# A change to a kernel

A Trainium2 kernel in Tile for eight cores. Each change is traced through the code before it is run; then its result is given, and at the end why.

## The inputs

From the reference program:

~~~python
D_MODEL = 2048
BATCH = 1
SEQ = 256
DEPTH = 2
HEAD_DIM = 128
N_HEADS_TOTAL = D_MODEL // HEAD_DIM
N_HEADS_C = N_HEADS_TOTAL // 4
N_HEADS_A = (N_HEADS_TOTAL - N_HEADS_C) // 2
N_HEADS_B = N_HEADS_TOTAL - N_HEADS_C - N_HEADS_A
DIFF_QK_DIM = HEAD_DIM // 2
WIDTH_A = N_HEADS_A * HEAD_DIM
WIDTH_B = N_HEADS_B * HEAD_DIM
WIDTH_C = N_HEADS_C * HEAD_DIM
MIX_WIDTH = WIDTH_A + WIDTH_B + WIDTH_C
IN_COLS = 3 * WIDTH_A + 3 * WIDTH_B + 2 * WIDTH_C
DILATION_PATTERNS = ((128, 1), (512, 4), (2048, 16))
BLK = 128
CHUNK = 128
ROPE_THETA = 500000.0
ROPE_FRACTION = 4
FFN_DIM = 5632
CONV_WIDTH = 3
EPS = 1e-6
kernel_name = "hybrid_dilated_diff_sgu_convffn"
_first_inputs = setup_float32
_narrow_inputs = setup_float32
~~~

The reference program's inputs, by name, type and shape, before any split over the cores:

~~~text
x: bfloat16 [1, 256, 2048]
norm_mix: bfloat16 [2, 2048]
w_in: bfloat16 [2, 2048, 5632]
lambda_q1: bfloat16 [2, 64]
lambda_k1: bfloat16 [2, 64]
lambda_q2: bfloat16 [2, 64]
lambda_k2: bfloat16 [2, 64]
diff_subln: bfloat16 [2, 128]
sgu_ln_g: bfloat16 [2, 512]
sgu_ln_b: bfloat16 [2, 512]
sgu_w: bfloat16 [2, 4, 128, 128]
sgu_b: bfloat16 [2, 4, 128]
w_out: bfloat16 [2, 2048, 2048]
norm_ffn: bfloat16 [2, 2048]
w_up: bfloat16 [2, 2048, 11264]
conv_w: bfloat16 [2, 3, 11264]
conv_b: bfloat16 [2, 11264]
w_down: bfloat16 [2, 5632, 2048]
norm_final: bfloat16 [2048]
~~~

## The kernel

This version passes the check below.

~~~python
import math
import numpy as np
import concourse.bass as bass
from concourse import mybir
ALU = mybir.AluOpType
AF = mybir.ActivationFunctionType
AX = mybir.AxisListType
BF = mybir.dt.bfloat16
F32 = mybir.dt.float32
P = 128
NC = 8
D = 2048
S = 256
KT = D // P
FSH = 704
UPW = 1472
FFN = 5632
EPS = 1e-6
NEG = -1e30
ALL = ("core_a", "core_b", "hbm")
def input_shard_spec():
    return {
        "w_out": (None, None, ALL),
        "w_down": (None, ALL, None),
        "norm_ffn": (None, ALL),
        "norm_final": (ALL,),
    }
def _tables():
    def rope(head_dim):
        rd = head_dim // 4
        inv = 1.0 / (500000.0 ** (np.arange(0, rd, 2, dtype=np.float64) / rd))
        ang = np.arange(S, dtype=np.float64)[:, None] * inv[None, :]
        return np.cos(ang).T, np.sin(ang).T
    cos = np.ones((2, P, S), np.float32)
    sin = np.zeros((2, P, S), np.float32)
    perm = np.zeros((2, P, P), np.float32)
    for kind, hd, starts in ((0, 128, (0,)), (1, 64, (0, 64))):
        c, s = rope(hd)
        n = c.shape[0]
        for st in starts:
            cos[kind, st : st + n] = c
            cos[kind, st + n : st + 2 * n] = c
            sin[kind, st : st + n] = s
            sin[kind, st + n : st + 2 * n] = s
            for i in range(n):
                perm[kind, st + n + i, st + i] = -1.0
                perm[kind, st + i, st + n + i] = 1.0
    q = np.arange(S)[:, None]
    k = np.arange(S)[None, :]
    d = q - k
    cnt = ((d >= 0) & (d <= 128)).astype(np.float64)
    cnt += (d >= 0) & (d % 4 == 0) & (d // 4 <= 128)
    cnt += (d >= 0) & (d % 16 == 0) & (d // 16 <= 128)
    full = np.full((2, S, S), NEG, np.float64)
    full[0][cnt > 0] = np.log(cnt[cnt > 0])
    full[1][d >= 0] = 0.0
    mask = -np.concatenate([full[:, :P, :P], full[:, P:, :]], axis=2)
    flags = np.zeros((NC, P, 8), np.float32)
    for r in range(NC):
        if r < 3:
            flags[r, :, 0] = -(128.0**-0.5)
        elif r < 6:
            flags[r, :64, 0] = -(64.0**-0.5)
            flags[r, 64:, 1] = -(64.0**-0.5)
            flags[r, :, 2] = 1.0
        else:
            flags[r, :, 4] = 1.0
        flags[r, :, 3] = 1.0 - flags[r, :, 2]
        flags[r, :, 6] = 128.0**0.5 * flags[r, :, 2]
        flags[r, :, 5] = 1.0 - flags[r, :, 4]
    kinds = [0, 0, 0, 1, 1, 1, 1, 1]
    trig = np.concatenate([cos, sin, perm], axis=2)[kinds]
    return trig.astype(np.float32), mask[kinds].astype(np.float32), flags
def kernel(tc, ins, outs):
    import ml_dtypes
    nc = tc.nc
    V, A, G, T, SY = nc.vector, nc.scalar, nc.gpsimd, nc.tensor, nc.sync
    trig_np, mask_np, flags_np = _tables()
    bf_np = ml_dtypes.bfloat16
    d_trig = nc.inline_tensor(trig_np.astype(bf_np), name="ctrig")
    d_mask = nc.inline_tensor(mask_np, name="cmask")
    d_flag = nc.inline_tensor(flags_np, name="cflag")
    d_id = nc.inline_tensor(np.eye(P, dtype=np.float32).astype(bf_np), name="cid")
    d_tri = nc.inline_tensor(np.triu(np.ones((P, P), np.float32)), name="ctri")
    out = outs[0]
    lam_init = [0.8 - 0.6 * math.exp(-0.3 * l) for l in range(2)]
    ps_ = SY.partition_id()
    pa_ = A.partition_id()
    pg_ = G.partition_id()
    with (
        tc.tile_pool(name="wts", bufs=1) as wts,
        tc.tile_pool(name="cst", bufs=1) as cst,
        tc.tile_pool(name="net", bufs=1) as net,
        tc.tile_pool(name="act", bufs=2) as act,
        tc.tile_pool(name="pacc", bufs=3, space=bass.MemoryType.PSUM) as pacc,
        tc.tile_pool(name="psc", bufs=1, space=bass.MemoryType.PSUM) as psc,
        tc.tile_pool(name="pmi", bufs=3, space=bass.MemoryType.PSUM) as pmi,
    ):
        xtt = wts.tile([P, 2, D], BF, tag="wup", name="xtt")
        xt = [xtt[:, h] for h in range(2)]
        for h in range(2):
            SY.dma_start(out=xt[h], in_=ins["x"][0, h * P : (h + 1) * P, :])
        ident = cst.tile([P, P], BF, name="ident")
        A.dma_start(out=ident[:], in_=d_id[:, :])
        g0r = cst.tile([16, P], BF, name="g0r")
        A.dma_start(out=g0r[:], in_=ins["norm_mix"][0].rearrange("(k p) -> k p", p=P))
        trig = cst.tile([P, 2 * S + P], BF, name="trig")
        A.dma_start(out=trig[:], in_=d_trig[bass.ds(pa_, 1)].rearrange("a p c -> (a p) c"))
        flag = cst.tile([P, 8], F32, name="flag")
        A.dma_start(out=flag[:], in_=d_flag[bass.ds(pa_, 1)].rearrange("a p c -> (a p) c"))
        xo = cst.tile([P, 2, 256], BF, name="xo")
        A.dma_start(out=xo[:], in_=ins["x"][0].rearrange("(h p) c -> p h c", p=P)[:, :, bass.ds(pa_ * 256, 256)])
        mask = cst.tile([P, 3 * P], F32, name="mask")
        A.dma_start(out=mask[:], in_=d_mask[bass.ds(pa_, 1)].rearrange("a p c -> (a p) c"))
        tri = cst.tile([P, P], F32, name="tri")
        G.dma_start(out=tri[:], in_=d_tri[:, :])
        w_in = [[None] * 3 for _ in range(2)]
        w_out, w_up, w_dn = [None] * 2, [None] * 2, [None] * 2
        qoff = ps_ * 256 + (ps_ // 3) * 1536
        koff = qoff + 768 - (ps_ // 6) * 768
        voff = qoff + 1536 - (ps_ // 6) * 1024
        why = "the core index is in range(8)"
        qoff, koff, voff = (
            nc.s_assert_within(SY.snap(v), 0, 5632 - 256, skip_runtime_bounds_check_because=why) for v in (qoff, koff, voff)
        )
        bulk = []
        def after(d, *others):
            for o in others:
                tc.add_manual_dep(
                    d.ins, o.ins.name,
                    mybir.DependencyInfo(mybir.DependencyClass.Sync, mybir.DependencyReason.DATA),
                    reason="bound the bulk loads in flight",
                )
        def pull(out, in_, gate=None):
            d = SY.dma_start(out=out, in_=in_)
            if len(bulk) >= 3 + 6:
                after(d, bulk[-3])
            if gate is not None:
                after(d, gate)
            bulk.append(d)
        def load_in(l):
            for j, off in ((2, voff), (0, qoff), (1, koff)):
                t = wts.tile([P, KT, 256], BF, name=f"win{j}")
                src = ins["w_in"][l].rearrange("(k p) c -> p k c", p=P)
                for c in range(2):
                    pull(out=t[:, c * 8 : c * 8 + 8, :], in_=src[:, c * 8 : c * 8 + 8, bass.ds(off, 256)])
                w_in[l][j] = t
        def load_out(l):
            t = wts.tile([P, KT, 256], BF, name="wout")
            for c in range(2):
                pull(out=t[:, c * 8 : c * 8 + 8], in_=ins["w_out"][l].rearrange("(k p) c -> p k c", p=P)[:, c * 8 : c * 8 + 8])
            w_out[l] = t
        def load_up(l, lo, hi, gate=None, extra=()):
            if lo == 0:
                w_up[l] = wts.tile([P, KT, UPW], BF, tag="wup", name="wup")
            t = w_up[l]
            src = ins["w_up"][l].rearrange("(k p) c -> p k c", p=P)
            extra = list(extra)
            for i in range(lo, hi):
                c, g = i // 2, i % 2
                pull(
                    out=t[:, 2 * c : 2 * c + 2, g * 768 : g * 768 + FSH],
                    in_=src[:, 2 * c : 2 * c + 2, bass.ds(ps_ * FSH + g * FFN, FSH)],
                    gate=gate if i == lo else None,
                )
                if extra:
                    extra.pop(0)()
        def fold_up(l):
            t = w_up[l]
            for c in range(2):
                G.tensor_copy(out=t[:, 8 * c : 8 * c + 8, FSH : FSH + 64], in_=t[:, 8 * c : 8 * c + 8, UPW - 64 : UPW])
        wdn = wts.tile([P, 6, D], BF, name="wdn")
        G.memset(wdn[64:128, 5, :], 0.0)
        def load_dn(l, gate=None):
            for k in range(5):
                pull(out=wdn[:, k, :], in_=ins["w_down"][l][k * P : (k + 1) * P, :], gate=gate if k == 0 else None)
            pull(out=wdn[0:64, 5, :], in_=ins["w_down"][l][640:704, :])
        load_in(0)
        CV = 0
        rows1 = cst.tile([32, P], BF, name="rows1")
        G.memset(rows1[:], 0.0)
        rows = cst.tile([P, P], BF, name="rows")
        G.memset(rows[:], 0.0)
        lamr = cst.tile([P, 4, 2, 64], BF, name="lamr")
        sgw = cst.tile([P, 2, 2, P], BF, name="sgw")
        sgb = cst.tile([1, 2, 2, P], BF, name="sgb")
        coff = (pg_ // 7) * 2
        for l in range(2):
            G.dma_start(out=sgw[:, l], in_=ins["sgu_w"][l][bass.ds(coff, 2)].rearrange("g i j -> i g j"))
        G.dma_start(out=sgb[:], in_=ins["sgu_b"][:, bass.ds(coff, 2), :].unsqueeze(0))
        G.dma_start(out=rows1[0:2, :], in_=ins["diff_subln"][:, :])
        G.dma_start(out=rows1[2:6, :], in_=ins["sgu_ln_g"][:, bass.ds(coff * 128, 256)].rearrange("l (m p) -> l m p", p=P))
        G.dma_start(out=rows1[6:10, :], in_=ins["sgu_ln_b"][:, bass.ds(coff * 128, 256)].rearrange("l (m p) -> l m p", p=P))
        for i, n in enumerate(("lambda_q1", "lambda_k1", "lambda_q2", "lambda_k2")):
            G.dma_start(out=lamr[:, i], in_=ins[n][:, :].unsqueeze(0).broadcast_to([P, 2, 64]))
        small = []
        def srow(out, in_):
            small.append(lambda: SY.dma_start(out=out, in_=in_))
        srow(rows[88:92, :], ins["norm_ffn"].rearrange("l (m p) -> l m p", p=P))
        srow(rows[92:94, :], ins["norm_mix"][1][bass.ds(ps_ * 256, 256)].rearrange("(m p) -> m p", p=P))
        srow(rows[94:96, :], ins["norm_final"][:].rearrange("(m p) -> m p", p=P))
        for g in range(2):
            o = ps_ * FSH + g * FFN
            srow(rows[CV + 40 * g : CV + 40 * g + 30, :], ins["conv_w"][:, :, bass.ds(o, 640)].rearrange("l k (t p) -> (l k) t p", p=P))
            srow(rows[CV + 40 * g + 30 : CV + 40 * g + 40, :], ins["conv_b"][:, bass.ds(o, 640)].rearrange("l (t p) -> l t p", p=P))
            srow(rows[CV + 80 : CV + 86, 64 * g : 64 * g + 64], ins["conv_w"][:, :, bass.ds(o + 640, 64)].rearrange("l k p -> (l k) p"))
            srow(rows[CV + 86 : CV + 88, 64 * g : 64 * g + 64], ins["conv_b"][:, bass.ds(o + 640, 64)])
        def ccol(l, j, t):
            if t == 5:
                return CV + (80 + l * 3 + j if j < 3 else 86 + l)
            g, t = (0, t) if t < 5 else (1, t - 6)
            return CV + 40 * g + ((l * 3 + j) * 5 + t if j < 3 else 30 + l * 5 + t)
        load_out(0)
        ones = cst.tile([P, P], F32, name="ones")
        V.memset(ones[:], 1.0)
        onesb = cst.tile([P, P], BF, name="onesb")
        V.memset(onesb[:], 1.0)
        mhalf = cst.tile([P, 2], F32, name="mhalf")
        V.memset(mhalf[:], -0.5)
        gxf = [net.tile([P, NC * 258], BF, name=f"gx0{h}") for h in range(2)]
        gxa = [t[:, 0 : NC * 256].rearrange("p (r a f) -> p r a f", r=NC, a=2) for t in gxf]
        gxb = [net.tile([P, NC, 2, P], BF, name=f"gx1{h}")[:] for h in range(2)]
        gx = [[gxa, gxb]] * 2
        sq = [[[net.tile([P, NC, 1], F32, name=f"sq{l}{j}{h}") for h in range(2)] for j in range(2)] for l in range(2)]
        fin = [t[:].rearrange("p (r f) -> p r f", r=NC) for t in gxf]
        mixall = [[net.tile([P, NC, 2, P], BF, name=f"mx{h}") for h in range(2)]] * 2
        stat = [[net.tile([P, NC, 2], F32, name=f"st{l}{h}") for h in range(2)] for l in range(2)]
        rso = mixall
        rsi = [[net.tile([P, 16, P], BF, name=f"rsi{h}") for h in range(2)]] * 2
        outsb = [t[:] for t in gxf] + gxb + [t[:] for a in sq for b in a for t in b]
        outsb += [t[:] for t in mixall[0]] + [t[:] for a in stat for t in a]
        with tc.collective(
            replica_groups=[list(range(8))],
            shared_outs=outsb,
            sems=40,
        ) as cc:
            nsem = [0]
            def gather(dst, src):
                s = cc.sems[nsem[0]]
                nsem[0] += 1
                pat = "R p f -> S p R f" if len(src.shape) == 2 else "R p a f -> S p R a f"
                inc = cc.remote_dma_broadcast_einops(dst, src, remote_sem=s, repeat=pat)
                cc.wait_inc(s, inc, acquire=[dst])
            def rscatter(dst, src):
                s = cc.sems[nsem[0]]
                nsem[0] += 1
                inc = cc.remote_dma_broadcast_einops(dst, src, remote_sem=s, rearrange="R p S f -> S p R f")
                cc.wait_inc(s, inc, acquire=[dst])
            g0p = pmi.tile([P, 16], BF, name="mi")
            T.transpose(g0p[:], g0r[:], ident[0:16, 0:16])
            g0 = cst.tile([P, 16], F32, name="g0")
            V.tensor_copy(out=g0[:], in_=g0p[:])
            gx0 = [gx[0][0][h].rearrange("p r a f -> p (r a) f") for h in range(2)]
            xs = [cst.tile([P, 2, P], F32, name=f"xs{h}") for h in range(2)]
            ssq0 = [cst.tile([P, 1], F32, name=f"ssq0{h}") for h in range(2)]
            for h in range(2):
                A.activation(rsi[0][h][:].rearrange("p c f -> p (c f)"), xt[h], AF.Square, scale=D**-0.5, accum_out=ssq0[h][:])
                for c in range(4):
                    tp = pmi.tile([P, 4, P], BF, name="mi")
                    for i in range(4):
                        k = c * 4 + i
                        T.transpose(tp[:, i], xt[h][:, k * P : (k + 1) * P], ident[:])
                    V.tensor_tensor(out=gx0[h][:, c * 4 : c * 4 + 4], in0=tp[:], in1=g0[:, c * 4 : c * 4 + 4].unsqueeze(2).broadcast_to([P, 4, P]), op=ALU.mult)
            def own_x():
                for h in range(2):
                    tp = pmi.tile([P, 2, P], BF, name="mi")
                    for i in range(2):
                        T.transpose(tp[:, i], xo[:, h, i * P : (i + 1) * P], ident[:])
                    V.tensor_copy(out=xs[h][:], in_=tp[:])
            cols = cst.tile([P, P], F32, name="cols")
            cols1 = cst.tile([P, 32], F32, name="cols1")
            nlam = cst.tile([P, 2], F32, name="nlam")
            geff = cst.tile([P, 2], F32, name="geff")
            lng = cst.tile([P, 2, 2], F32, name="lng")
            wmT = [cst.tile([P, 2, P], BF, name=f"wmT{l}") for l in range(2)]
            BT = [cst.tile([P, 2, P], F32, name=f"BT{l}") for l in range(2)]
            def setup_cols():
                cp = pmi.tile([P, P], BF, name="mi")
                T.transpose(cp[:], rows[:], ident[:])
                V.tensor_copy(out=cols[:], in_=cp[:])
                V.tensor_scalar(out=cols[:, CV + 40 : CV + 80], in0=cols[:, CV + 40 : CV + 80], scalar1=0.5, scalar2=None, op0=ALU.mult)
                V.tensor_scalar(out=cols[64:128, CV + 80 : CV + 88], in0=cols[64:128, CV + 80 : CV + 88], scalar1=0.5, scalar2=None, op0=ALU.mult)
            def setup_lam():
                cp = pmi.tile([P, 32], BF, name="mi")
                T.transpose(cp[:], rows1[:], ident[0:32, 0:32])
                V.tensor_copy(out=cols1[:], in_=cp[:])
                lp = cst.tile([P, 2, 2, 64], F32, name="lp")
                V.tensor_tensor(out=lp[:], in0=lamr[:, 0::2], in1=lamr[:, 1::2], op=ALU.mult)
                ls = cst.tile([P, 2, 2], F32, name="ls")
                V.tensor_reduce(out=ls[:], in_=lp[:], axis=AX.X, op=ALU.add)
                le = cst.tile([P, 2, 2], F32, name="le")
                A.activation(le[:], ls[:], AF.Exp)
                for l in range(2):
                    V.tensor_sub(out=nlam[:, l : l + 1], in0=le[:, 1, l : l + 1], in1=le[:, 0, l : l + 1])
                    V.tensor_scalar(out=nlam[:, l : l + 1], in0=nlam[:, l : l + 1], scalar1=-lam_init[l], scalar2=flag[:, 2:3], op0=ALU.add, op1=ALU.mult)
                    V.tensor_scalar(out=geff[:, l : l + 1], in0=cols1[:, l : 1 + l], scalar1=1.0 - lam_init[l], scalar2=flag[:, 2:3], op0=ALU.mult, op1=ALU.mult)
                    V.tensor_scalar(out=geff[:, l : l + 1], in0=geff[:, l : l + 1], scalar1=flag[:, 3:4], scalar2=flag[:, 5:6], op0=ALU.add, op1=ALU.mult)
                    V.tensor_scalar(out=lng[:, l], in0=cols1[:, 2 + 2 * l : 4 + 2 * l], scalar1=flag[:, 4:5], scalar2=None, op0=ALU.mult)
            def setup_sgu(l):
                wp_ = pmi.tile([P, 2, P], BF, name="mi")
                for s in range(2):
                    T.transpose(wp_[:, s], sgw[:, l, s], ident[:])
                V.tensor_tensor(out=wmT[l][:], in0=wp_[:], in1=tri[:].unsqueeze(1).broadcast_to([P, 2, P]), op=ALU.mult)
                ra = pmi.tile([P, 2, 2, P], F32, name="mi")
                T.matmul(ra[:, 0], onesb[:], wmT[l][:], start=True, stop=True)
                T.matmul(ra[:, 1], onesb[0:1, :], sgb[:, l], start=True, stop=True)
                rb = cst.tile([P, 2, P], F32, name="rb")
                for s in range(2):
                    V.tensor_scalar(out=rb[:, s], in0=ra[:, 0, s], scalar1=cols1[:, 6 + 2 * l + s : 7 + 2 * l + s], scalar2=None, op0=ALU.mult)
                V.tensor_tensor(out=rb[:], in0=rb[:], in1=ra[:, 1], op=ALU.add)
                V.tensor_scalar(out=BT[l][:], in0=rb[:], scalar1=flag[:, 4:5], scalar2=None, op0=ALU.mult)
            def rsqrt(out, x, eps):
                if eps is not None:
                    G.tensor_scalar(out=out, in0=x, scalar1=eps, scalar2=None, op0=ALU.add)
                    x = out
                G.tensor_tensor(out=out, in0=x, in1=mhalf[:, 0 : x.shape[1]], op=ALU.pow)
            def rstd_of(ms, eps=EPS):
                r = act.tile([P, 1], F32, name="rr", bufs=4)
                rsqrt(r[:], ms, eps)
                return r
            def bcast(r):
                dg = act.tile([P, P], F32, name="dg")
                V.tensor_scalar(out=dg[:], in0=ident[:], scalar1=r[:], scalar2=None, op0=ALU.mult)
                pr = pmi.tile([P, P], F32, name="mi")
                T.matmul(pr[:], ones[:], dg[:], start=True, stop=True)
                R = act.tile([P, P], F32, name="R", bufs=4)
                V.tensor_copy(out=R[:], in_=pr[:])
                return R
            def rstd_from(sqt):
                tot = act.tile([P, 1], F32, name="tot")
                V.tensor_reduce(out=tot[:], in_=sqt.rearrange("p r o -> p o r"), axis=AX.X, op=ALU.add)
                return rstd_of(tot[:], None)
            kT = [cst.tile([P, 2, S], BF, name="kT")] * 2
            vS = [cst.tile([P, 2, 256], BF, name="vS")] * 2
            ub = [cst.tile([P, 11, S + 2], BF, name=f"ub{l}") for l in range(1)] * 2
            V.memset(ub[0][:, :, 0:2], 0.0)
            hb = [cst.tile([P, 6, P], BF, name=f"hb{h}") for h in range(2)]
            for h in range(2):
                V.memset(hb[h][64:128, 5], 0.0)
            def sumsq(h):
                x2 = act.tile([P, 2, P], BF, name="x2")
                A.activation(x2[:], xs[h][:], AF.Square)
                pq = pmi.tile([P, 1], F32, name="mi")
                for m in range(2):
                    T.matmul(pq[:], x2[:, m], onesb[:, 0:1], start=(m == 0), stop=(m == 1))
                return pq
            def scaled(h, gcol):
                g = act.tile([P, 2, P], BF, name="gxs")
                for m in range(2):
                    V.tensor_scalar(out=g[:, m], in0=xs[h][:, m], scalar1=cols[:, gcol + m : gcol + m + 1], scalar2=None, op0=ALU.mult)
                return g
            def send_x(h, gcol, dst, dsq):
                g = scaled(h, gcol)
                gather(dst, g[:])
                pq = sumsq(h)
                sqs = act.tile([P, 1], F32, name="sqs")
                V.tensor_scalar(out=sqs[:], in0=pq[:], scalar1=1.0 / D, scalar2=EPS / NC, op0=ALU.mult, op1=ALU.add)
                gather(dsq[:], sqs[:])
            def xk(l, j, h, k):
                return gx[l][j][h][:, k // 2, k % 2]
            class Mixer:
                def __init__(m, l, h):
                    m.l, m.h = l, h
                    m.nk = (h + 1) * P
                    m.hs = slice(h * P, (h + 1) * P)
                def pre(m):
                    l, h = m.l, m.h
                    m.r = rstd_of(ssq0[h][:]) if l == 0 else rstd_from(sq[l][0][h][:])
                    m.R = bcast(m.r)
                    m.cr = act.tile([P, 2, P], BF, name="cr")
                    V.tensor_tensor(out=m.cr[:, 0], in0=trig[:, h * P : (h + 1) * P], in1=m.R[:], op=ALU.mult)
                    V.tensor_tensor(out=m.cr[:, 1], in0=trig[:, S + h * P : S + (h + 1) * P], in1=m.R[:], op=ALU.mult)
                def pv_(m):
                    m.vac = pacc.tile([P, 256], F32, name="acc")
                    for k in range(KT):
                        T.matmul(m.vac[:], xk(m.l, 0, m.h, k), w_in[m.l][2][:, k, :], start=(k == 0), stop=(k == KT - 1))
                def ev(m):
                    m.gv = act.tile([P, 256], F32, name="gv")
                    st = act.tile([P, 2], F32, name="stl")
                    A.activation(m.gv[:], m.vac[:], AF.Gelu, scale=m.r[:], accum_out=st[:, 0:1])
                    gj = act.tile([P, 256], BF, name="gj")
                    A.activation(gj[:], m.gv[:], AF.Square, scale=512.0**-0.5, accum_out=st[:, 1:2])
                    gather(stat[m.l][m.h][:], st[:])
                    A.activation(vS[m.l][:, m.h], m.vac[:], AF.Copy, scale=m.r[:])
                def pq_(m, c0=0, c1=4):
                    if c0 == 0:
                        m.acc = pacc.tile([P, 4, P], F32, name="acc")
                    for c in range(c0, c1):
                        for k in range(KT):
                            T.matmul(m.acc[:, c], w_in[m.l][c // 2][:, k, (c % 2) * P : (c % 2 + 1) * P], xk(m.l, 0, m.h, k), start=(k == 0), stop=(k == KT - 1))
                def eu(m):
                    m.uR = act.tile([P, 2, P], BF, name="uR")
                    V.tensor_tensor(out=m.uR[:], in0=m.acc[:, 0:2], in1=m.R[:].unsqueeze(1).broadcast_to([P, 2, P]), op=ALU.mult)
                def gelu_u(m):
                    m.gu = act.tile([P, 2, P], BF, name="gu")
                    A.activation(m.gu[:], m.uR[:], AF.Gelu)
                def rot(m):
                    l = m.l
                    raw = act.tile([P, 4, P], BF, name="raw")
                    m.gate = A.activation(raw[:], m.acc[:], AF.Copy)
                    rot = pmi.tile([P, 4, P], F32, name="mi")
                    T.matmul(rot[:], trig[:, 2 * S :], raw[:], start=True, stop=True)
                    t1 = act.tile([P, 4, P], BF, name="t1")
                    V.tensor_tensor(out=t1[:], in0=raw[:], in1=m.cr[:, 0:1].broadcast_to([P, 4, P]), op=ALU.mult)
                    t2 = act.tile([P, 4, P], BF, name="t2", bufs=1)
                    V.tensor_tensor(out=t2[:], in0=rot[:], in1=m.cr[:, 1:2].broadcast_to([P, 4, P]), op=ALU.mult)
                    qr = act.tile([P, 2, P], BF, name="qr")
                    V.tensor_tensor(out=qr[:], in0=t1[:, 0:2], in1=t2[:, 0:2], op=ALU.add)
                    m.qm = act.tile([P, 2, 2, P], BF, name="qm")
                    A.activation(m.qm[:, 0], qr[:], AF.Copy, scale=flag[:, 0:1])
                    V.tensor_tensor(out=kT[l][:, :, m.hs], in0=t1[:, 2:4], in1=t2[:, 2:4], op=ALU.add)
                    V.tensor_scalar(out=m.qm[:, 1], in0=qr[:], scalar1=flag[:, 1:2], scalar2=None, op0=ALU.mult)
                def sc(m):
                    nk, l = m.nk, m.l
                    mk = mask[:, 0:P] if m.h == 0 else mask[:, P:]
                    mx = act.tile([P, 4], F32, name="mx")
                    m.E = act.tile([P, 2, 2, S], BF, name="E", bufs=1)
                    m.sl = act.tile([P, 4], F32, name="sl")
                    m.dg = act.tile([P, 4, P], BF, name="pdg")
                    scs = []
                    for s in range(2):
                        sc = psc.tile([P, 2, S], F32, name=f"sc{s}")
                        for j in range(2):
                            T.matmul(sc[:, j, 0:nk], m.qm[:, j, s], kT[l][:, s, 0:nk], start=True, stop=True)
                        scs.append(sc)
                    for s in range(2):
                        sm = act.tile([P, 2, S], F32, name="sm")
                        for j in range(2):
                            i = 2 * s + j
                            V.tensor_tensor_reduce(
                                out=sm[:, j, 0:nk], in0=scs[s][:, j, 0:nk], in1=mk, scale=1.0, scalar=3.0e38,
                                op0=ALU.add, op1=ALU.min, accum_out=mx[:, i : i + 1],
                            )
                            A.activation(m.E[:, s, j, 0:nk], sm[:, j, 0:nk], AF.Exp, scale=-1.0, bias=mx[:, i : i + 1], accum_out=m.sl[:, i : i + 1])
                def tr(m):
                    h, l = m.h, m.l
                    rl = act.tile([P, 4], F32, name="rl")
                    tp = pmi.tile([P, 2, 2, P], F32, name="mi")
                    pT = act.tile([P, 2, 2, P], BF, name="pT")
                    m.pT = pT
                    for s in range(2):
                        V.reciprocal(out=rl[:, 2 * s : 2 * s + 2], in_=m.sl[:, 2 * s : 2 * s + 2])
                        A.activation(m.dg[:, 2 * s], ident[:], AF.Copy, scale=rl[:, 2 * s : 2 * s + 1])
                        V.tensor_scalar(out=m.dg[:, 2 * s + 1], in0=ident[:], scalar1=rl[:, 2 * s + 1 : 2 * s + 2], scalar2=nlam[:, l : l + 1], op0=ALU.mult, op1=ALU.mult)
                        for kb in range(h + 1):
                            for j in range(2):
                                T.matmul(tp[:, s, kb], m.E[:, s, j, kb * P : (kb + 1) * P], m.dg[:, 2 * s + j], start=(j == 0), stop=(j == 1))
                    A.activation(pT[:, 0, 0 : h + 1], tp[:, 0, 0 : h + 1], AF.Copy)
                    V.tensor_copy(out=pT[:, 1, 0 : h + 1], in_=tp[:, 1, 0 : h + 1])
                def pv(m):
                    h, l = m.h, m.l
                    o = pmi.tile([P, 2, P], F32, name="mi")
                    for s in range(2):
                        for kb in range(h + 1):
                            T.matmul(o[:, s], m.pT[:, s, kb], vS[l][:, kb, s * P : (s + 1) * P], start=(kb == 0), stop=(kb == h))
                    os_ = act.tile([P, 2], F32, name="os")
                    oj = act.tile([P, 2, P], BF, name="oj")
                    for s in range(2):
                        A.activation(oj[:, s], o[:, s], AF.Square, accum_out=os_[:, s : s + 1])
                    orr = act.tile([P, 2], F32, name="orr")
                    rsqrt(orr[:], os_[:], P * EPS)
                    V.tensor_scalar(out=orr[:], in0=orr[:], scalar1=flag[:, 6:7], scalar2=flag[:, 3:4], op0=ALU.mult, op1=ALU.add)
                    m.on = act.tile([P, 2, P], BF, name="on")
                    V.tensor_scalar(out=m.on[:, 0], in0=o[:, 0], scalar1=orr[:, 0:1], scalar2=None, op0=ALU.mult)
                    A.activation(m.on[:, 1], o[:, 1], AF.Copy, scale=orr[:, 1:2])
                def ln(m):
                    l, h = m.l, m.h
                    st = stat[l][h]
                    ms = act.tile([P, 4], F32, name="ms")
                    V.tensor_tensor(out=ms[:, 0:2], in0=st[:, 6], in1=st[:, 7], op=ALU.add)
                    V.tensor_scalar(out=ms[:, 2:3], in0=ms[:, 0:1], scalar1=-1.0 / 512, scalar2=None, op0=ALU.mult)
                    V.scalar_tensor_tensor(out=ms[:, 3:4], in0=ms[:, 2:3], scalar=ms[:, 2:3], in1=ms[:, 1:2], op0=ALU.mult, op1=ALU.subtract)
                    V.tensor_scalar(out=ms[:, 3:4], in0=ms[:, 3:4], scalar1=-1.0, scalar2=0.0, op0=ALU.mult, op1=ALU.max)
                    vr = act.tile([P, 1], F32, name="vr")
                    rsqrt(vr[:], ms[:, 3:4], EPS)
                    m.vh = act.tile([P, 256], BF, name="vh")
                    V.tensor_scalar(out=m.vh[:], in0=m.gv[:], scalar1=ms[:, 2:3], scalar2=vr[:], op0=ALU.add, op1=ALU.mult)
                def y(m):
                    l = m.l
                    yp = pmi.tile([P, 2, P], F32, name="mi")
                    for s in range(2):
                        T.matmul(yp[:, s], m.vh[:, s * P : (s + 1) * P], wmT[l][:, s], start=True, stop=True)
                    m.yc = act.tile([P, 2, P], F32, name="yc")
                    for s in range(2):
                        V.scalar_tensor_tensor(out=m.yc[:, s], in0=yp[:, s], scalar=lng[:, l, s : s + 1], in1=BT[l][:, s], op0=ALU.mult, op1=ALU.add)
                def yu(m):
                    V.tensor_tensor(out=m.yc[:], in0=m.yc[:], in1=m.gu[:], op=ALU.mult)
                def join(m):
                    op_ = pmi.tile([P, 2, P], BF, name="mi")
                    for s in range(2):
                        T.transpose(op_[:, s], m.on[:, s], ident[:])
                    mx_ = act.tile([P, 2, P], BF, name="mix")
                    V.scalar_tensor_tensor(out=mx_[:], in0=op_[:], scalar=geff[:, m.l : m.l + 1], in1=m.yc[:], op0=ALU.mult, op1=ALU.add)
                    gather(mixall[m.l][m.h][:], mx_[:])
            def outproj(l, h):
                acc = pacc.tile([P, 2, P], F32, name="acc")
                for m in range(2):
                    for k in range(KT):
                        T.matmul(acc[:, m], w_out[l][:, k, m * P : (m + 1) * P], mixall[l][h][:, k // 2, k % 2], start=(k == 0), stop=(k == KT - 1))
                V.tensor_tensor(out=xs[h][:], in0=xs[h][:], in1=acc[:], op=ALU.add)
                send_x(h, 88 + 2 * l, gx[l][1][h], sq[l][1][h])
            GROUPS = [[0, 1, 6, 7], [2, 3, 8, 9], [4, 10, 5]]
            class Ffn:
                def __init__(m, l, h):
                    m.l, m.h = l, h
                def pre(m):
                    m.R = bcast(rstd_from(sq[m.l][1][m.h][:]))
                def group(m, gi):
                    l, h = m.l, m.h
                    u, R, lo = ub[l], m.R, h * P
                    grp = GROUPS[gi]
                    n = len(grp)
                    acc = pacc.tile([P, 4, P], F32, name="acc")
                    for i, t in enumerate(grp):
                        for k in range(KT):
                            o = t * P if t < 6 else 768 + (t - 6) * P
                            w = w_up[l][:, k, o : o + P]
                            T.matmul(acc[:, i], w, xk(l, 1, h, k), start=(k == 0), stop=(k == KT - 1))
                    c = act.tile([P, 4, P], BF, name="cc")
                    m1 = act.tile([P, 4, P], BF, name="m1")
                    if n == 4:
                        for i, t in ((0, grp[0]), (2, grp[2])):
                            m.gate = V.tensor_tensor(out=u[:, t : t + 2, 2 + lo : 2 + lo + P], in0=acc[:, i : i + 2], in1=R[:].unsqueeze(1).broadcast_to([P, 2, P]), op=ALU.mult)
                    else:
                        for i, t in enumerate(grp):
                            V.tensor_tensor(out=u[:, t, 2 + lo : 2 + lo + P], in0=acc[:, i], in1=R[:], op=ALU.mult)
                    for i, t in enumerate(grp):
                        w = lambda j: cols[:, ccol(l, j, t) : ccol(l, j, t) + 1]
                        A.activation(c[:, i], u[:, t, lo + 2 : lo + 2 + P], AF.Identity, bias=w(3), scale=w(2))
                        A.activation(m1[:, i], u[:, t, lo + 1 : lo + 1 + P], AF.Copy, scale=w(1))
                        V.scalar_tensor_tensor(out=c[:, i], in0=u[:, t, lo : lo + P], scalar=w(0), in1=c[:, i], op0=ALU.mult, op1=ALU.add)
                    V.tensor_tensor(out=c[:, 0:n], in0=c[:, 0:n], in1=m1[:, 0:n], op=ALU.add)
                    th = act.tile([P, 2, P], BF, name="th")
                    gsl = c[:, 0:2] if n == 4 else c[:, 0:3:2]
                    A.activation(th[:], gsl, AF.Tanh, scale=0.5)
                    V.scalar_tensor_tensor(out=th[:], in0=th[:], scalar=1.0, in1=gsl, op0=ALU.add, op1=ALU.mult)
                    if n == 4:
                        V.tensor_tensor(out=hb[h][:, grp[0] : grp[0] + 2], in0=th[:], in1=c[:, 2:4], op=ALU.mult)
                    else:
                        V.tensor_tensor(out=hb[h][:, 4], in0=th[:, 0], in1=c[:, 1], op=ALU.mult)
                        V.tensor_tensor(out=hb[h][0:64, 5], in0=th[0:64, 1], in1=c[64:128, 2], op=ALU.mult)
            def down(l, h):
                for q in range(4):
                    acc = pacc.tile([P, 4, P], F32, name="acc")
                    for i in range(4):
                        ct = q * 4 + i
                        for k in range(6):
                            T.matmul(acc[:, i], wdn[:, k, ct * P : (ct + 1) * P], hb[h][:, k], start=(k == 0), stop=(k == 5))
                    if q % 2 == 0:
                        A.activation(rsi[l][h][:, q * 4 : q * 4 + 4], acc[:], AF.Copy)
                    else:
                        V.tensor_copy(out=rsi[l][h][:, q * 4 : q * 4 + 4], in_=acc[:])
                rscatter(rso[l][h][:].rearrange("p r m f -> p r (m f)"), rsi[l][h][:].rearrange("p (s m) f -> p s (m f)", m=2))
            def sum_send(l, h):
                sm = pacc.tile([P, 2, P], F32, name="acc")
                for r in range(NC):
                    T.matmul(sm[:].rearrange("p m f -> p (m f)"), ident[:], rso[l][h][:, r].rearrange("p m f -> p (m f)"), start=(r == 0), stop=(r == NC - 1))
                V.tensor_tensor(out=xs[h][:], in0=xs[h][:], in1=sm[:], op=ALU.add)
                if l == 0:
                    send_x(h, 92, gx[1][0][h], sq[1][0][h])
                else:
                    final_send(h)
            def final_send(h):
                g = scaled(h, 94)
                pq = sumsq(h)
                fp = pmi.tile([P, 2, P], BF, name="mi")
                for m in range(2):
                    T.transpose(fp[:, m], g[:, m], ident[:])
                fs = act.tile([P, 129], F32, name="fs")
                V.tensor_scalar(out=fs[:, 128:129], in0=pq[:], scalar1=1.0 / D, scalar2=EPS / NC, op0=ALU.mult, op1=ALU.add)
                V.tensor_copy(out=fs[:, 0:128].bitcast(BF), in_=fp[:].rearrange("p m f -> p (m f)"))
                gather(fin[h].bitcast(F32), fs[:])
            def final_out(h):
                r = rstd_from(fin[h].bitcast(F32)[:, :, 128:129])
                ob = rsi[1][h][:].rearrange("p c f -> p (c f)").rearrange("p (r f) -> p r f", r=NC)
                V.tensor_scalar(out=ob, in0=fin[h][:, :, 0:256], scalar1=r[:], scalar2=None, op0=ALU.mult)
                SY.dma_start(out=out[0, h * P : (h + 1) * P, :], in_=rsi[1][h][:].rearrange("p c f -> p (c f)"))
            for l in range(2):
                a, b = Mixer(l, 0), Mixer(l, 1)
                if l == 0:
                    a.pre()
                    b.pre()
                    a.pv_()
                    a.ev()
                    b.pv_()
                    b.ev()
                    load_up(0, 0, 16, extra=small)
                    load_dn(0)
                    setup_lam()
                    a.pq_(0, 2)
                    a.eu()
                    a.gelu_u()
                    b.pq_(0, 2)
                    b.eu()
                    setup_sgu(0)
                    a.pq_(2, 4)
                    a.rot()
                    b.pq_(2, 4)
                    a.ln()
                    own_x()
                else:
                    a = a1
                    a.rot()
                    load_up(1, 9, 16, gate=a.gate)
                    b.pre()
                    a.ln()
                    a.sc()
                    b.pv_()
                    b.ev()
                    b.pq_()
                    b.eu()
                if l == 0:
                    a.sc()
                b.rot()
                a.y()
                a.yu()
                a.tr()
                a.pv()
                b.ln()
                b.sc()
                a.join()
                if l == 0:
                    setup_cols()
                b.gelu_u()
                b.y()
                b.tr()
                outproj(l, 0)
                b.yu()
                b.pv()
                b.join()
                if l == 0:
                    load_in(1)
                    setup_sgu(1)
                fold_up(l)
                f0, f1 = Ffn(l, 0), Ffn(l, 1)
                f0.pre()
                f0.group(0)
                outproj(l, 1)
                if l == 0:
                    load_out(1)
                else:
                    load_dn(1, gate=f0.gate)
                f0.group(1)
                f1.pre()
                f0.group(2)
                f1.group(0)
                down(l, 0)
                f1.group(1)
                sum_send(l, 0)
                f1.group(2)
                if l == 0:
                    load_up(1, 0, 9)
                down(l, 1)
                if l == 0:
                    a1 = Mixer(1, 0)
                    a1.pre()
                    a1.pv_()
                    a1.ev()
                    a1.pq_(0, 2)
                    a1.eu()
                    a1.gelu_u()
                    sum_send(l, 1)
                    a1.pq_(2, 4)
                else:
                    final_out(0)
                    sum_send(l, 1)
                    final_out(1)
~~~

## The check

Each version is built for the chip and then run in the instruction-level simulator with its race detector on. The run must end, and the outputs must be finite and agree with the reference within bounds. A version can fail by a data race, a semaphore race, a deadlock, NaN or inf, wrong values, a read of memory that it has not written, or a refusal by the build. The simulator fills memory that was never written with NaN and refuses most reads of bytes that still belong to an earlier tile. Tile gives a tile its slot at its first write; tiles of one tag take their slots in the order in which the code first writes them, while other ready work may be reordered; a deadlock over slots is found when the kernel is built.

## Change 1, to the kernel above

~~~diff
--- before.py
+++ after.py
@@ -133,7 +133,7 @@
                 )
         def pull(out, in_, gate=None):
             d = SY.dma_start(out=out, in_=in_)
-            if len(bulk) >= 3 + 6:
+            if len(bulk) >= 3:
                 after(d, bulk[-3])
             if gate is not None:
                 after(d, gate)
@@ -191,8 +191,6 @@
         G.dma_start(out=rows1[0:2, :], in_=ins["diff_subln"][:, :])
         G.dma_start(out=rows1[2:6, :], in_=ins["sgu_ln_g"][:, bass.ds(coff * 128, 256)].rearrange("l (m p) -> l m p", p=P))
         G.dma_start(out=rows1[6:10, :], in_=ins["sgu_ln_b"][:, bass.ds(coff * 128, 256)].rearrange("l (m p) -> l m p", p=P))
-        for i, n in enumerate(("lambda_q1", "lambda_k1", "lambda_q2", "lambda_k2")):
-            G.dma_start(out=lamr[:, i], in_=ins[n][:, :].unsqueeze(0).broadcast_to([P, 2, 64]))
         small = []
         def srow(out, in_):
             small.append(lambda: SY.dma_start(out=out, in_=in_))
@@ -229,11 +227,10 @@
         rsi = [[net.tile([P, 16, P], BF, name=f"rsi{h}") for h in range(2)]] * 2
         outsb = [t[:] for t in gxf] + gxb + [t[:] for a in sq for b in a for t in b]
         outsb += [t[:] for t in mixall[0]] + [t[:] for a in stat for t in a]
-        with tc.collective(
-            replica_groups=[list(range(8))],
-            shared_outs=outsb,
-            sems=40,
-        ) as cc:
+        with (
+            tc.collective(replica_groups=[list(range(8))], shared_outs=outsb, sems=40) as cc,
+            tc.manual_schedule(),
+        ):
             nsem = [0]
             def gather(dst, src):
                 s = cc.sems[nsem[0]]
@@ -280,10 +277,10 @@
                 V.tensor_copy(out=cols[:], in_=cp[:])
                 V.tensor_scalar(out=cols[:, CV + 40 : CV + 80], in0=cols[:, CV + 40 : CV + 80], scalar1=0.5, scalar2=None, op0=ALU.mult)
                 V.tensor_scalar(out=cols[64:128, CV + 80 : CV + 88], in0=cols[64:128, CV + 80 : CV + 88], scalar1=0.5, scalar2=None, op0=ALU.mult)
+            def load_lam():
+                for i, n in enumerate(("lambda_q1", "lambda_k1", "lambda_q2", "lambda_k2")):
+                    G.dma_start(out=lamr[:, i], in_=ins[n][:, :].unsqueeze(0).broadcast_to([P, 2, 64]))
             def setup_lam():
-                cp = pmi.tile([P, 32], BF, name="mi")
-                T.transpose(cp[:], rows1[:], ident[0:32, 0:32])
-                V.tensor_copy(out=cols1[:], in_=cp[:])
                 lp = cst.tile([P, 2, 2, 64], F32, name="lp")
                 V.tensor_tensor(out=lp[:], in0=lamr[:, 0::2], in1=lamr[:, 1::2], op=ALU.mult)
                 ls = cst.tile([P, 2, 2], F32, name="ls")
@@ -296,6 +293,10 @@
                     V.tensor_scalar(out=geff[:, l : l + 1], in0=cols1[:, l : 1 + l], scalar1=1.0 - lam_init[l], scalar2=flag[:, 2:3], op0=ALU.mult, op1=ALU.mult)
                     V.tensor_scalar(out=geff[:, l : l + 1], in0=geff[:, l : l + 1], scalar1=flag[:, 3:4], scalar2=flag[:, 5:6], op0=ALU.add, op1=ALU.mult)
                     V.tensor_scalar(out=lng[:, l], in0=cols1[:, 2 + 2 * l : 4 + 2 * l], scalar1=flag[:, 4:5], scalar2=None, op0=ALU.mult)
+            def setup_rows1():
+                cp = pmi.tile([P, 32], BF, name="mi")
+                T.transpose(cp[:], rows1[:], ident[0:32, 0:32])
+                V.tensor_copy(out=cols1[:], in_=cp[:])
             def setup_sgu(l):
                 wp_ = pmi.tile([P, 2, P], BF, name="mi")
                 for s in range(2):
@@ -394,21 +395,23 @@
                 def gelu_u(m):
                     m.gu = act.tile([P, 2, P], BF, name="gu")
                     A.activation(m.gu[:], m.uR[:], AF.Gelu)
-                def rot(m):
-                    l = m.l
-                    raw = act.tile([P, 4, P], BF, name="raw")
-                    m.gate = A.activation(raw[:], m.acc[:], AF.Copy)
-                    rot = pmi.tile([P, 4, P], F32, name="mi")
+                def rope(m, part):
+                    l, c = m.l, slice(2 * part, 2 * part + 2)
+                    raw = act.tile([P, 2, P], BF, name="raw")
+                    m.gate = A.activation(raw[:], m.acc[:, c], AF.Copy)
+                    rot = pmi.tile([P, 2, P], F32, name="mi")
                     T.matmul(rot[:], trig[:, 2 * S :], raw[:], start=True, stop=True)
-                    t1 = act.tile([P, 4, P], BF, name="t1")
-                    V.tensor_tensor(out=t1[:], in0=raw[:], in1=m.cr[:, 0:1].broadcast_to([P, 4, P]), op=ALU.mult)
-                    t2 = act.tile([P, 4, P], BF, name="t2", bufs=1)
-                    V.tensor_tensor(out=t2[:], in0=rot[:], in1=m.cr[:, 1:2].broadcast_to([P, 4, P]), op=ALU.mult)
+                    t1 = act.tile([P, 2, P], BF, name="t1")
+                    V.tensor_tensor(out=t1[:], in0=raw[:], in1=m.cr[:, 0:1].broadcast_to([P, 2, P]), op=ALU.mult)
+                    t2 = act.tile([P, 2, P], BF, name="t2")
+                    V.tensor_tensor(out=t2[:], in0=rot[:], in1=m.cr[:, 1:2].broadcast_to([P, 2, P]), op=ALU.mult)
+                    if part == 1:
+                        V.tensor_tensor(out=kT[l][:, :, m.hs], in0=t1[:], in1=t2[:], op=ALU.add)
+                        return
                     qr = act.tile([P, 2, P], BF, name="qr")
-                    V.tensor_tensor(out=qr[:], in0=t1[:, 0:2], in1=t2[:, 0:2], op=ALU.add)
+                    V.tensor_tensor(out=qr[:], in0=t1[:], in1=t2[:], op=ALU.add)
                     m.qm = act.tile([P, 2, 2, P], BF, name="qm")
                     A.activation(m.qm[:, 0], qr[:], AF.Copy, scale=flag[:, 0:1])
-                    V.tensor_tensor(out=kT[l][:, :, m.hs], in0=t1[:, 2:4], in1=t2[:, 2:4], op=ALU.add)
                     V.tensor_scalar(out=m.qm[:, 1], in0=qr[:], scalar1=flag[:, 1:2], scalar2=None, op0=ALU.mult)
                 def sc(m):
                     nk, l = m.nk, m.l
@@ -502,20 +505,24 @@
             GROUPS = [[0, 1, 6, 7], [2, 3, 8, 9], [4, 10, 5]]
             class Ffn:
                 def __init__(m, l, h):
-                    m.l, m.h = l, h
+                    m.l, m.h, m.acc = l, h, {}
                 def pre(m):
                     m.R = bcast(rstd_from(sq[m.l][1][m.h][:]))
-                def group(m, gi):
+                def mm(m, gi):
                     l, h = m.l, m.h
-                    u, R, lo = ub[l], m.R, h * P
                     grp = GROUPS[gi]
-                    n = len(grp)
                     acc = pacc.tile([P, 4, P], F32, name="acc")
                     for i, t in enumerate(grp):
                         for k in range(KT):
                             o = t * P if t < 6 else 768 + (t - 6) * P
                             w = w_up[l][:, k, o : o + P]
                             T.matmul(acc[:, i], w, xk(l, 1, h, k), start=(k == 0), stop=(k == KT - 1))
+                    m.acc[gi] = acc
+                def ev(m, gi):
+                    l, h = m.l, m.h
+                    u, R, lo = ub[l], m.R, h * P
+                    grp, acc = GROUPS[gi], m.acc[gi]
+                    n = len(grp)
                     c = act.tile([P, 4, P], BF, name="cc")
                     m1 = act.tile([P, 4, P], BF, name="m1")
                     if n == 4:
@@ -575,92 +582,119 @@
                 ob = rsi[1][h][:].rearrange("p c f -> p (c f)").rearrange("p (r f) -> p r f", r=NC)
                 V.tensor_scalar(out=ob, in0=fin[h][:, :, 0:256], scalar1=r[:], scalar2=None, op0=ALU.mult)
                 SY.dma_start(out=out[0, h * P : (h + 1) * P, :], in_=rsi[1][h][:].rearrange("p c f -> p (c f)"))
+            a, b = Mixer(0, 0), Mixer(0, 1)
+            load_up(0, 0, 16, extra=small)
+            load_dn(0)
             for l in range(2):
-                a, b = Mixer(l, 0), Mixer(l, 1)
                 if l == 0:
+                    a.pv_()
                     a.pre()
-                    b.pre()
-                    a.pv_()
                     a.ev()
                     b.pv_()
+                    b.pre()
                     b.ev()
-                    load_up(0, 0, 16, extra=small)
-                    load_dn(0)
-                    setup_lam()
+                    load_lam()
                     a.pq_(0, 2)
                     a.eu()
                     a.gelu_u()
+                    a.rope(0)
                     b.pq_(0, 2)
                     b.eu()
+                    b.rope(0)
+                    setup_rows1()
                     setup_sgu(0)
                     a.pq_(2, 4)
-                    a.rot()
+                    a.rope(1)
                     b.pq_(2, 4)
+                    setup_lam()
+                    a.sc()
+                    b.rope(1)
                     a.ln()
+                    a.y()
+                    a.yu()
+                    a.tr()
+                    a.pv()
+                    b.sc()
                     own_x()
+                    a.join()
+                    b.ln()
+                    b.y()
+                    b.tr()
+                    b.gelu_u()
+                    b.pv()
+                    b.yu()
+                    setup_cols()
+                    b.join()
+                    outproj(0, 0)
+                    setup_sgu(1)
+                    load_in(1)
                 else:
-                    a = a1
-                    a.rot()
+                    b = Mixer(1, 1)
                     load_up(1, 9, 16, gate=a.gate)
+                    a.sc()
+                    a.ln()
+                    a.y()
+                    a.yu()
+                    b.pv_()
                     b.pre()
-                    a.ln()
-                    a.sc()
-                    b.pv_()
+                    a.tr()
+                    b.pq_(0, 1)
+                    a.pv()
+                    b.pq_(1, 2)
+                    b.rope(0)
+                    b.eu()
+                    b.pq_(2, 3)
+                    a.join()
                     b.ev()
-                    b.pq_()
-                    b.eu()
-                if l == 0:
-                    a.sc()
-                b.rot()
-                a.y()
-                a.yu()
-                a.tr()
-                a.pv()
-                b.ln()
-                b.sc()
-                a.join()
-                if l == 0:
-                    setup_cols()
-                b.gelu_u()
-                b.y()
-                b.tr()
-                outproj(l, 0)
-                b.yu()
-                b.pv()
-                b.join()
-                if l == 0:
-                    load_in(1)
-                    setup_sgu(1)
+                    b.gelu_u()
+                    b.pq_(3, 4)
+                    b.rope(1)
+                    b.sc()
+                    outproj(1, 0)
+                    b.tr()
+                    b.pv()
+                    b.ln()
+                    b.y()
+                    b.yu()
+                    b.join()
                 fold_up(l)
                 f0, f1 = Ffn(l, 0), Ffn(l, 1)
+                f0.mm(0)
                 f0.pre()
-                f0.group(0)
+                f0.ev(0)
                 outproj(l, 1)
                 if l == 0:
                     load_out(1)
                 else:
                     load_dn(1, gate=f0.gate)
-                f0.group(1)
+                f0.mm(1)
+                f0.ev(1)
+                f0.mm(2)
                 f1.pre()
-                f0.group(2)
-                f1.group(0)
+                f0.ev(2)
+                f1.mm(0)
+                f1.ev(0)
                 down(l, 0)
-                f1.group(1)
+                f1.mm(1)
                 sum_send(l, 0)
-                f1.group(2)
+                f1.ev(1)
+                f1.mm(2)
+                f1.ev(2)
                 if l == 0:
                     load_up(1, 0, 9)
                 down(l, 1)
                 if l == 0:
-                    a1 = Mixer(1, 0)
-                    a1.pre()
-                    a1.pv_()
-                    a1.ev()
-                    a1.pq_(0, 2)
-                    a1.eu()
-                    a1.gelu_u()
+                    a = Mixer(1, 0)
+                    a.pv_()
+                    a.pre()
+                    a.ev()
+                    a.pq_(0, 2)
+                    a.eu()
+                    a.gelu_u()
+                    a.rope(0)
                     sum_send(l, 1)
-                    a1.pq_(2, 4)
+                    a.pq_(2, 4)
+                    a.rope(1)
                 else:
                     final_out(0)
                     sum_send(l, 1)
~~~

### Trace

1. The hunks in order.
 - `pull` chains each bulk load to `bulk[-3]` from the fourth load on, not the tenth.
 - The four `lamr` DMAs move into `load_lam`.
 - `tc.manual_schedule()` wraps the collective body.
 - `setup_lam` loses the `rows1` transpose, which becomes `setup_rows1`.
 - `rot` becomes `rope(part)` with half-size `raw`, `t1`, `t2` and `rot` tiles, and `t2` goes from one buffer to two.
 - `Ffn.group` splits into `mm` and `ev`, joined through `m.acc[gi]`.
 - The main sequence is reordered for both layers, and `load_up(0,...)` and `load_dn(0)` come first.

2. Bulk chain. `load_in(0)` makes loads 0 to 5. Load 3 now waits for 0, 4 for 1, 5 for 2. `load_out(0)` is 6 and 7, and the first `load_up` is 8, waiting for 5. Every edge points to a load issued earlier on SY, because `bulk.append(d)` comes after `after(d, bulk[-3])`. No cycle comes from this.

3. Does the gate close a cycle? `load_up(1, 9, 16, gate=a.gate)` runs in layer 1. `a` is then the `Mixer(1, 0)` made at the end of layer 0, whose `a.rope(1)` has set `m.gate`. `load_dn(1, gate=f0.gate)` follows `f0.ev(0)`, whose group `[0, 1, 6, 7]` has n = 4 and sets `m.gate`. Both gates are instructions written earlier.

4. The body of `manual_schedule` is not printed. Read as keeping code order on each engine, the danger is a tile whose first write needs a slot that is freed only by a later line. The tags are walked with that in mind.

5. Tag `acc`, three banks, layer 0: a.vac, b.vac, a.acc, b.acc. The fourth needs a.vac, last read in `a.ev`, which precedes `b.pq_(0, 2)`. `outproj(0,0)` is fifth and needs b.vac, read in `b.ev`. `f0.mm(0)` needs a.acc, last read by `a.rope(1)`; `outproj(0,1)` needs b.acc, last read by `b.rope(1)`. All of these lie earlier.

6. The split Ffn: `f0.mm(1)`, `f0.ev(1)`, `f0.mm(2)`, `f1.pre`, `f0.ev(2)` keep one live Ffn accumulator. At `f1.mm(1)`, `sum_send`, `f1.ev(1)` two are live, and `f1.mm(2)` comes third, after the `ev`. `down` drains each of its four before the next. At the layer join, a.vac, a.acc and the `sum_send(0,1)` tile take three slots. Then b.vac needs a.vac (drained by `a.ev`), and b.acc and `outproj(1,0)` take the slots of a.acc (drained by `a.rope(1)`) and of the `sum_send` tile. The late `b.ev` precedes `outproj(1,0)`, so the ring never needs a later line.

7. Tag `mi`, three banks: each of `bcast`, `rope`, `tr`, `pv`, `y`, `join`, `setup_rows1` and `setup_sgu` drains its tile within the same call. `sc0` and `sc1` with one buffer each are drained inside `sc`.

8. `E` has one buffer. Layer 0 has `a.sc`, `a.tr`, `b.sc`, `b.tr`; layer 1 keeps that order, as `a.tr` comes well before `b.sc`. `qm` has two: a and b in layer 0, then a(1) in `a.rope(0)` after `a.sc` of layer 0, and b(1) after `b.sc`. `gv`, `uR`, `gu`, `vh`, `yc`, `pT` and `on` likewise have their third tile after the last use of the first. `R` and `rr` have four buffers; the fifth, for `Mixer(1,0)`, replaces layer 0's a, which is finished.

9. Accumulation bits: `a.pq_(2, 4)` writes slices 2 and 3 of a bank whose slices 0 and 1 are complete. The Trainium skill (PSUM) says `first_mm` clears written-bits and not data, so slices 0 and 1 stay readable; nothing adds to them again. In layer 1, `b.pq_(0,1)` through `(3,4)` each finish a slice's 16 matmuls before the next starts, and only c0 = 0 allocates. PE writes against the ACT and DVE reads of the bank are covered by the same-bank dependencies between engines that are traced for a tile.

10. Shapes in `rope`: `m.acc[:, c]` is [128,2,128] into `raw`. `rot` is 256 fp32, 1 KiB, half a bank. `t1` takes `cr[:, 0:1]` broadcast to [P,2,P]. `t2` has one PSUM operand, `rot`. Part 0 gives `qm`, part 1 gives `kT[:, :, m.hs]`; c = 0,1 are q and 2,3 are k through `c // 2`, so the halves match the old split. SBUF use does not grow.

11. Who writes what the moved reads use? `a.pre` sets `m.r`, `m.R` and `m.cr` before `ev`, `eu` and `rope`; `pv_` uses none of them. `setup_rows1` writes `cols1` before `setup_sgu(0)` reads `cols1[:, 6..]` and before `setup_lam`. `load_lam` fills `lamr` before `setup_lam`. `nlam`, `lng` and `geff` are then written before `a.tr`, `a.y` and `a.join`. `own_x` writes `xs` before `outproj(0,0)`, and `setup_cols` writes `cols` before that call's `scaled(h, 88)`. `rows` gets 11 small loads within the 16 trips of `load_up`, all early.

12. Shared buffers. `kT` columns 0:128 are rewritten by a(1) after `b.sc` of layer 0, and columns 128:256 by `b.rope(1)` after `a.sc`, which reads only nk = 128. `vS[:, 1]` is rewritten by b(1) `ev` in layer 1; `a.pv` there reads only block 0. In `ub`, `f1` reads columns 128 and 129, written by `f0.ev` of the same group, always earlier. `load_in(1)` follows every `pq_` of layer 0, `load_out(1)` follows `outproj(0,1)`, `load_up(1,0,9)` follows `f1.mm(2)`, and `load_dn(1)` follows `down(0,1)`.

13. Cross-core buffers: `mixall[h]` goes join, outproj, rscatter, sum_send, and then join in layer 1; code order keeps each reader before the next overwrite. `gxa` is refilled by `sum_send(0, h)` after layer 0's projections, and `fin[0]` after layer 1's. Could a peer write too soon? Whether any release by the receiver is inside the collective helper cannot be told, since its lines are not printed. All cores run one order, and each gather is issued before its first consumer, so no core waits on a line that a peer has put behind that wait. Gathers total 14 + 12 = 26, within 40 semaphores.

14. The quadrant-crossing `V.tensor_tensor` on `th[0:64, 1]` and `c[64:128, 2]` keeps its place at the end of `ev`, but its followers change. The Trainium skill (VectorE) makes a later instruction hang only if it is exposed without a wait or a held instruction; the hold for such DVE pairs belongs to the dependency pass, not to the written order.

15. Weighing: no slot, operand or ordering fault was found. The riskiest new thing is in-order issue with `f1.mm(1)` open across `sum_send`; the three `acc` slots and `f1.ev(1)` standing before `f1.mm(2)` close it. What remains is unprinted: how `manual_schedule` places the collective's signals, where a deadlock would be the likeliest failure. The forecast is a pass.

Verdict before the run: it passes the check (chance of passing: 80 in 100).

### Result

The version passed the check.

## Why change 1 passed

A near version read memory that it had not written, or went out of bounds:

~~~text
concourse.bass_interp.WorkerFailure: Worker process crashed during simulation: 1 (exit code 1), 2 (exit code 1), 3 (exit code 1), 4 (exit code 1), 5 (exit code 1), 6 (exit code 1), 7 (exit code 1), 8 (exit code 1)
Worker 1 raised RuntimeError: Attempt to read data for sbuf tensor cols1_255 (id: 53) accessed memory that's uninitialized
(The other workers' errors are in this exception's `raised`, and on stderr.)
~~~

From that version to this one:

~~~diff
--- before.py
+++ after.py
@@ -282,7 +282,4 @@
                     G.dma_start(out=lamr[:, i], in_=ins[n][:, :].unsqueeze(0).broadcast_to([P, 2, 64]))
             def setup_lam():
-                cp = pmi.tile([P, 32], BF, name="mi")
-                T.transpose(cp[:], rows1[:], ident[0:32, 0:32])
-                V.tensor_copy(out=cols1[:], in_=cp[:])
                 lp = cst.tile([P, 2, 2, 64], F32, name="lp")
                 V.tensor_tensor(out=lp[:], in0=lamr[:, 0::2], in1=lamr[:, 1::2], op=ALU.mult)
@@ -297,4 +294,8 @@
                     V.tensor_scalar(out=geff[:, l : l + 1], in0=geff[:, l : l + 1], scalar1=flag[:, 3:4], scalar2=flag[:, 5:6], op0=ALU.add, op1=ALU.mult)
                     V.tensor_scalar(out=lng[:, l], in0=cols1[:, 2 + 2 * l : 4 + 2 * l], scalar1=flag[:, 4:5], scalar2=None, op0=ALU.mult)
+            def setup_rows1():
+                cp = pmi.tile([P, 32], BF, name="mi")
+                T.transpose(cp[:], rows1[:], ident[0:32, 0:32])
+                V.tensor_copy(out=cols1[:], in_=cp[:])
             def setup_sgu(l):
                 wp_ = pmi.tile([P, 2, P], BF, name="mi")
@@ -601,4 +602,5 @@
                     b.eu()
                     b.rope(0)
+                    setup_rows1()
                     setup_sgu(0)
                     a.pq_(2, 4)
@@ -641,14 +643,14 @@
                     b.pq_(1, 2)
                     b.rope(0)
+                    b.eu()
                     b.pq_(2, 3)
                     a.join()
+                    b.ev()
+                    b.gelu_u()
                     b.pq_(3, 4)
                     b.rope(1)
                     b.sc()
-                    b.eu()
                     outproj(1, 0)
                     b.tr()
-                    b.ev()
-                    b.gelu_u()
                     b.pv()
                     b.ln()
~~~

The place where the near version broke is the moved setup of `cols1`. `setup_sgu(0)` reads it as `scalar1=cols1[:, 6 + 2 * l + s : 7 + 2 * l + s]`, but this change calls `setup_lam()` only after `b.pq_(2, 4)`, which is later. In the kernel before the change, `setup_lam()` itself held the transpose of `rows1` and `V.tensor_copy(out=cols1[:], in_=cp[:])`, and stood before `setup_sgu(0)`; that order protected the read.

The change takes those lines out into `setup_rows1()` and calls it directly before `setup_sgu(0)`. The near version kept them inside the late `setup_lam()` and had no such call. The other lines that differ move `b.eu`, `b.ev` and `b.gelu_u` within layer 1, and none of them touches `cols1`. Its run stopped with `sbuf tensor cols1_255 (id: 53) accessed memory that's uninitialized`. The message does not name the instruction, but the code leaves one reader: the `rb` multiply in `setup_sgu(0)` is the only use of `cols1` that the near version places before the write.

The deciding rule comes from the code and the message: a read depends only on writes traced before it, so a writer placed later gives no order that could fill the bytes first. The `geff` and `lng` reads in `setup_lam()` also follow the new call. The near version was not run on a chip.

The trace in hindsight. The forecast was right. Step 11 decided it: `setup_rows1` writes `cols1` before `setup_sgu(0)` and before `setup_lam` read it, the very order whose absence stopped the near version. The recount agrees: 11 small loads, 14 + 12 = 26 sends including the scatters, and a three-slot `acc` ring that never needs a later line. Step 4 guessed what `manual_schedule` does, step 13 left the receiver's release to an unprinted helper, and step 14 relied on an unprinted dependency pass. The pass settles for the simulator that no deadlock or race arises from the first two; for the hazard in step 14 it is no proof for the chip. Step 15 ranked the `acc` ring as riskiest, though the near failure lay in `cols1`.

To carry over. When a setup function is moved later in hand-ordered code, list every buffer it writes and check each one's first reader in the new order. A writer that serves an earlier reader must be called before it, here by splitting it out.
